# A change to a kernel

A Trainium2 kernel in Tile. Each change is traced through the code before it is run; then its result is given, and at the end why.

## The inputs

From the reference program:

~~~python
D_MODEL = 1024
BATCH = 1
SEQ = 512
DEPTH = 2
MIX_WIDTH = D_MODEL // 2
RET_HEAD_DIM = 128
RET_HEADS = MIX_WIDTH // RET_HEAD_DIM
RET_CHUNK = 128
ROPE_BASE = 10000.0
RWKV_HEAD_DIM = 64
RWKV_HEADS = MIX_WIDTH // RWKV_HEAD_DIM
DECAY_LORA = 64
AAA_LORA = 64
GATE_LORA = 128
CONV_WIDTH = 3
N_BRANCHES = 3
RET_COLS = 4 * MIX_WIDTH
RWKV_COLS = 3 * MIX_WIDTH + DECAY_LORA + AAA_LORA + GATE_LORA
CONV_COLS = 3 * MIX_WIDTH
IN_COLS = RET_COLS + RWKV_COLS + CONV_COLS
N_GROUPS = 4
EXPERTS_PER_GROUP = 8
N_EXPERTS = N_GROUPS * EXPERTS_PER_GROUP
EXPERT_FF = D_MODEL // 2
TOP_K = 2
MOE_BLOCK = 128
NORM_EPS = 1e-6
HEAD_NORM_EPS = 1e-5
RWKV_NORM_EPS = 64e-5
kernel_name = 'hybrid_retention_rwkv7_shortconv_hmoe_block'
F32 = jnp.float32
~~~

The reference program's inputs, by name, type and shape:

~~~text
x: float32 [1, 512, 1024]
c: float32 [1, 1024]
positions: int32 [1, 512]
norm1_g: float32 [2, 1024]
norm2_g: float32 [2, 1024]
final_norm_g: float32 [1024]
w_ada: float32 [2, 1024, 6144]
b_ada: float32 [2, 6144]
w_in: float32 [2, 1024, 5376]
w_gate: float32 [2, 1024, 3072]
b_gate: float32 [2, 3072]
ret_gn_g: float32 [2, 512]
rwkv_mu: float32 [2, 1792]
rwkv_w0: float32 [2, 512]
rwkv_w_lora: float32 [2, 64, 512]
rwkv_a0: float32 [2, 512]
rwkv_a_lora: float32 [2, 64, 512]
rwkv_g_lora: float32 [2, 128, 512]
rwkv_k_k: float32 [2, 512]
rwkv_k_a: float32 [2, 512]
rwkv_r_k: float32 [2, 8, 64]
rwkv_gn_g: float32 [2, 512]
conv_w: float32 [2, 3, 512]
w_branch: float32 [2, 3, 512, 1024]
w_o: float32 [2, 1024, 1024]
w_router_group: float32 [2, 1024, 4]
b_router_group: float32 [2, 4]
w_router_expert: float32 [2, 1024, 32]
b_router_expert: float32 [2, 32]
w_exp_gate: float32 [2, 32, 1024, 512]
w_exp_up: float32 [2, 32, 1024, 512]
w_exp_down: float32 [2, 32, 512, 1024]
~~~

## The kernel

This version passes the check below. Parts that the changes do not touch are left out, as marked.

~~~python
import math
from contextlib import ExitStack
import numpy as np
import concourse.bass as bass
import concourse.tile as tile
from concourse import mybir
F32 = mybir.dt.float32
F32R = mybir.dt.float32r
I32 = mybir.dt.int32
AF = mybir.ActivationFunctionType
OP = mybir.AluOpType
AX = mybir.AxisListType
PSUM = bass.MemoryType.PSUM
D = 1024
S = 512
L = 2
NT = S // 128
KB = D // 128
MW = 512
NE = 32
NG = 4
EG = 8
FF = 512
CAP = 64
RWKV0 = 2048
CONV0 = 2048 + 1792
CDEC = math.exp(-0.5)
BIG = 1.0e30
CW = {}
# ... lines 30 to 32 left out
    parts = {}
# ... lines 34 to 69 left out
CONSTS = _consts()
LG = [math.log1p(-(2.0 ** (-5.0 - h))) for h in range(4)]
VROWS = {}
def _vrows():
    o = 0
    for n, r in (("norm1_g", 8), ("norm2_g", 8), ("b_ada", 48), ("b_gate", 24), ("ret_gn_g", 4), ("rwkv_w0", 4),
                 ("rwkv_a0", 4), ("rwkv_k_k", 4), ("rwkv_k_a", 4), ("rwkv_r_k", 4), ("rwkv_gn_g", 4),
                 ("pad", 12), ("rwkv_mu", 14), ("conv_w", 12)):
        VROWS[n] = (o, r)
        o += r
    return o
NV = _vrows()
MERGE = [(d, i) for d in range(8) for i in (0, 2, 1)]
class Arena:
    count = 0
    def __init__(self, nc, base, start, size, bufs=1):
        self.nc, self.base, self.pos, self.end, self.bufs, self.tags = nc, base, start, start + size, bufs, {}
    def tile(self, shape, dt, tag=None, name=None, bufs=None):
        n = int(np.prod(shape[1:]))
        tag = tag or name
        bufs = bufs or self.bufs
        kind = F32R if dt == F32R else F32
        if tag not in self.tags:
            size = (n + 7) // 8 * 8
            slots = []
            for i in range(bufs):
                Arena.count += 1
                slots.append(self.nc.alloc_sbuf_tensor_at("%s_at%d" % (tag, Arena.count), [128, size], kind,
                                                          offset=self.base + 4 * (self.pos + size * i)).ap())
            self.tags[tag] = [slots, size, kind, 0]
            self.pos += size * bufs
            assert self.pos <= self.end, (tag, self.pos, self.end)
        t = self.tags[tag]
        assert n <= t[1] and bufs == len(t[0]) and kind == t[2], (tag, n, t[1], bufs)
        ap = t[0][t[3] % bufs][:shape[0], :n]
        t[3] += 1
        if dt != kind:
            ap = ap.bitcast(dt)
        if len(shape) > 2:
            names = ["d%d" % i for i in range(len(shape) - 1)]
            ap = ap.rearrange("p (%s) -> p %s" % (" ".join(names), " ".join(names)),
                              **{a: b for a, b in zip(names[1:], shape[2:])})
        return ap
    def __enter__(self):
        return self
    def __exit__(self, *a):
        return False
def _kb(a, b):
    return int(a * 256), int((b - a) * 256)
SB_ALL = 207.75
SB_CP = (0, 15.25)
SB_W = (15.25, 47.25)
SB_HT = (47.25, 79.25)
SB_X = (79.25, 95.25)
SB_MG = (95.25, 111.25)
SB_MT = (111.25, 143.25)
SB_YS = (143.25, 191.25)
SB_YIN = (191.25, 199.25)
SB_MISC = (199.25, 206.5)
SB_FILL = (206.5, 207.75)
SB_RING = tuple(47.25 + 8 * i for i in range(4)) + tuple(143.25 + 8 * i for i in range(6))
SB_LAST = (CW["i2"][0] + 7) // 8 * 8 / 256
SB_RING2 = (15.25, 23.25, 31.25, 191.25)
SB_XG = (39.25, 47.25)
SB_EXTRA = (27.25, 31.25)
SB_WX = (15.25, 19.25, 23.25, 31.25, 35.25, 191.25, 195.25)
AHEAD = 7
SB_MIX = (79.25, 207.75)
class Kern:
    def __init__(self, ctx, tc, I, out, dbg=None):
        self.tc, self.nc, self.I, self.out = tc, tc.nc, I, out
        self.dbg = dbg or {}
        e = ctx.enter_context
        self.base = (self.nc._sbuf_addr_for_side("left") + 31) // 32 * 32
        self.dr = e(tc.tile_pool(name="dr", bufs=1, space=bass.MemoryType.DRAM))
        self.ps = e(tc.tile_pool(name="ps", bufs=1, space=PSUM))
        self.cp = self.area(SB_CP)
        self.wp = self.area(SB_W, 4)
        self.early, self.ready, self.todo = {}, {}, []
        self.xres = self.area(SB_X).tile([128, NT, D], F32, name="x")
    def area(self, at, bufs=1):
        return Arena(self.nc, self.base, *_kb(*at), bufs=bufs)
    def c(self, name):
        o, n = CW[name]
        n1 = CW["i2"][0]
        return self.consts[0][:, o:o + n] if o < n1 else self.consts[1][:, o - n1:o - n1 + n]
    def psum(self, tag="sm"):
        return self.ps.tile([128, 512], F32, tag=tag, name="ps_" + tag, bufs={"mm": 2, "sm": 4, "rt": 2}[tag])
    def rsqrt(self, pool, x, n):
        nc = self.nc
        y = pool.tile([128, n], F32, tag="rsq_y%d" % n, name="rsq_y", bufs=2)
        s = pool.tile([128, n], F32, tag="rsq_s%d" % n, name="rsq_s", bufs=2)
        xh = pool.tile([128, n], F32, tag="rsq_x%d" % n, name="rsq_x", bufs=2)
        nc.vector.tensor_scalar(y.bitcast(I32), x.bitcast(I32), -0.5, float(0x5F3759DF), op0=OP.mult, op1=OP.add)
        nc.vector.tensor_scalar(xh, x, -0.5, None, op0=OP.mult)
        for _ in range(3):
            nc.vector.tensor_tensor(s, y, y, op=OP.mult)
            nc.vector.tensor_tensor(s, s, xh, op=OP.mult)
            nc.vector.scalar_tensor_tensor(y, s, 1.5, y, op0=OP.add, op1=OP.mult)
        return y
    def split(self, hi, lo, src, eng=None):
        nc = self.nc
        nc.scalar.activation(hi, src, AF.Copy)
        (eng or nc.vector).tensor_tensor(lo, src, hi.bitcast(F32), op=OP.subtract)
    def setup(self):
        nc, I = self.nc, self.I
        n0, n1 = CW["before"][0], CW["i2"][0]
        self.consts = [self.cp.tile([128, n], F32, name="consts%d" % i) for i, n in enumerate((n1, CONSTS.shape[1] - n1))]
        self.cv = [self.cp.tile([128, NV], F32, name="cv%d" % l) for l in range(L)]
# ... lines 179 to 181 left out
        self.cosT = self.cp.tile([128, S], F32, name="cosT")
        self.sinT = self.cp.tile([128, S], F32, name="sinT")
        self.scol = self.cp.tile([128, 8], F32, name="scol")
        for l in range(L):
            nc.scalar.dma_start(self.cv[l], I["vecs"][l])
        self.mod = [self.cp.tile([128, 48], F32, name="mod%d" % l) for l in range(L)]
        self.mod_a = [self.cp.tile([128, 8], F32, name="mod_a%d" % i) for i in range(2)]
        dram = lambda shape, name: self.dr.tile(shape, F32, name=name)
# ... lines 190 to 194 left out
    def x_src(self, l):
        return self.I["x"].rearrange("b s d -> (b s) d") if l == 0 else self.x_dram
    def col(self, l, name, i=0, n=1):
        o, r = VROWS[name]
        return self.cv[l][:, o + i:o + i + n]
    def rope_tables(self, pool):
        nc, I = self.nc, self.I
        pi = pool.tile([128, S], I32, name="posi")
        nc.sync.dma_start(pi, I["positions"].rearrange("b s -> (b s)")[None, :].to_broadcast([128, S]))
        a = pool.tile([128, S], F32, name="ang")
        nc.vector.tensor_copy(a, pi)
        nc.vector.tensor_scalar(a, a, self.c("invf"), None, op0=OP.mult)
        n = pool.tile([128, S], F32, name="nturn")
# ... lines 208 to 218 left out
        b = pool.tile([128, S], F32, name="angc")
        m = pool.tile([128, S], F32, name="angm")
# ... lines 221 to 225 left out
    def silu_c(self, pool):
        nc, I = self.nc, self.I
        cT = pool.tile([128, 8], F32, name="cT")
        nc.sync.dma_start(cT, I["c"])
        nc.scalar.activation(self.scol, cT, AF.Silu)
    def ada_load(self, pool, l, pieces):
        res = []
        for p in pieces:
            w = pool.tile([128, 2, 8, 128], F32, tag="w_ada", name="w_ada", bufs=8)
            self.nc.sync.dma_start(w, self.I["w_ada"][l, 2 * p:2 * p + 2].rearrange("b p k c -> p b k c"))
            res.append((p, w))
        return res
    def ada(self, pool, l, loaded):
        nc = self.nc
        rows = []
        for p, w in loaded:
# ... lines 242 to 246 left out
            r = pool.tile([128, 256], F32, tag="ada_rows", name="ada_rows", bufs=2)
# ... lines 248 to 254 left out
    def fill(self, n=1):
        nc = self.nc
        for _ in range(min(n, len(self.todo))):
            l, u = self.todo.pop(0)
            w = self.wp.tile([128, 8, 128], F32, tag="raw", name="w_ada")
            nc.sync.dma_start(w, self.I["w_ada"][l, u])
            nc.gpsimd.tensor_tensor(w, w, self.scol[:, :, None].to_broadcast([128, 8, 128]), op=OP.mult)
            acc = self.fp.tile([128, 128], F32, tag="acc", name="acc", bufs=2)
            nc.vector.tensor_reduce(acc, w.rearrange("p k c -> p c k"), axis=AX.X, op=OP.add)
            pc = self.psum("rt")
            nc.tensor.matmul(pc[:, :1], acc, self.c("ones")[:, :1], start=True, stop=True)
            nc.vector.tensor_tensor(self.mod[l][:, u:u + 1], pc[:, :1], self.col(l, "b_ada", u), op=OP.add)
    def mod_cols(self, l, which):
        nc = self.nc
        g = self.col(l, "norm1_g" if which == 0 else "norm2_g", 0, 8)
        sh = self.mod[l][:, 24 * which:24 * which + 8]
        sc = self.mod[l][:, 24 * which + 8:24 * which + 16]
        a = self.mod_a[which]
        nc.vector.scalar_tensor_tensor(a, sc, 1.0, g, op0=OP.add, op1=OP.mult)
        return a, sh
    def inv_rms(self, pool, ss, n):
        self.nc.vector.tensor_scalar(ss, ss, 1.0 / D, 1e-6, op0=OP.mult, op1=OP.add)
        return self.rsqrt(pool, ss, n)
    def wsplit(self, src, kblocks, eng=None, pool=None, bufs=2):
        nc, pool = self.nc, pool or self.wp
        raw = self.wp.tile([128, 8, 128], F32, tag="raw", name="raw")[:, :kblocks]
        nc.sync.dma_start(raw, src)
        hi = pool.tile([128, 8, 128], F32R, tag="whi", name="whi", bufs=bufs)[:, :kblocks]
        lo = pool.tile([128, 8, 128], F32R, tag="wlo", name="wlo", bufs=bufs)[:, :kblocks]
        self.split(hi, lo, raw, eng)
        return hi, lo
    def mm3(self, ps, w, x, kblocks):
        n, last = 0, 3 * kblocks - 1
        for k in range(kblocks):
            for a, b in ((0, 0), (0, 1), (1, 0)):
                self.nc.tensor.matmul(ps, w[a][:, k], x[b][:, k], start=n == 0, stop=n == last)
                n += 1
    def proj(self, l, name, col0, nblk, eng=None):
        for i in range(nblk):
            at = col0 + i * 128
            ps = self.ready.pop((name, l, at), None)
            if ps is None:
                w = self.early.pop((name, l, at), None) or self.wsplit(self.I[name][l, at // 128], 8, eng)
                ps = self.psum("mm")
                self.mm3(ps, w, self.hT, 8)
            yield ps
    def norm1(self, l):
# ... lines 302 to 305 left out
        hT = self.hT = (ht.tile([128, 8, S], F32R, name="hTh"), ht.tile([128, 8, S], F32R, name="hTl"))
        first = [RWKV0 + o for o in (3 * MW, 3 * MW + 128, MW, MW + 128)]
        w_in = lambda at: self.I["w_in"][l, at // 128]
        if l == 0:
# ... lines 310 to 317 left out
            ss = np_.tile([128, NT], F32, name="ss")
            for t in range(NT):
                junk = np_.tile([128, D], F32, tag="junk", name="junk")
# ... lines 321 to 330 left out
        R = np_.tile([128, S], F32, name="R")
        nc.scalar.activation(R, pr, AF.Copy)
        a, b = self.mod_a[0], self.mod[l][:, :8]
        def turned(k):
            pt = self.psum()
            for t in range(NT):
                nc.tensor.transpose(pt[:, t * 128:(t + 1) * 128], x[:, t, k * 128:(k + 1) * 128], c("ident"))
            return pt
        def parts(k, h):
            nc.scalar.activation(hT[0][:, k], h, AF.Identity, bias=b[:, k:k + 1])
            if k % 2:
                nc.scalar.activation(h, h, AF.Identity, bias=b[:, k:k + 1])
                nc.gpsimd.tensor_tensor(hT[1][:, k], h, hT[0][:, k].bitcast(F32), op=OP.subtract)
            else:
                nc.vector.scalar_tensor_tensor(hT[1][:, k], h, b[:, k:k + 1], hT[0][:, k].bitcast(F32),
                                               op0=OP.add, op1=OP.subtract)
        if l:
            self.mod_cols(l, 0)
            for k in range(8):
                h = np_.tile([128, S], F32, tag="h", name="h", bufs=4)
# ... lines 351 to 353 left out
        xr = np_.tile([128, 8, S], F32, name="xr")
# ... lines 355 to 357 left out
        for u in range(5):
# ... lines 359 to 365 left out
            for k in (2 * u, 2 * u + 1) if u < 4 else ():
                nc.vector.scalar_tensor_tensor(a[:, k:k + 1], self.mod[0][:, 8 + k:9 + k], 1.0, self.col(0, "norm1_g", k),
                                               op0=OP.add, op1=OP.mult)
                h = np_.tile([128, S], F32, tag="h", name="h", bufs=2)
# ... lines 370 to 374 left out
    def ss_rows(self, pool, ssx):
        ss = pool.tile([128, NT], F32, name="ss")
        self.nc.vector.tensor_tensor(ss, ssx[:, 0], ssx[:, 1], op=OP.add)
        return ss
    def dense(self, l):
# ... lines 380 to 382 left out
        def area(n, at=None, bufs=1):
            nonlocal o
            a = o if at is None else at
            o = max(o, a + n)
            return self.area((a, a + n), bufs)
# ... lines 388 to 404 left out
        self.hb = self.fp.tile([128, 24], F32, name="hb")
# ... lines 406 to 414 left out
    def put(self, i, b, y):
        self.nc.sync.dma_start(self.yd[i][b * 128:(b + 1) * 128], y)
    def ret(self, l, pool, between):
        nc, c = self.nc, self.c
        b2 = lambda tag: pool.tile([128, S], F32, tag=tag, name=tag)
        def blk(o, h):
            ps = next(self.proj(l, "w_in", o * MW + h * 128, 1, nc.gpsimd))
            self.fill()
            return ps
        A, B, C, Dt, E, F, G, H = "rA rB rC rD rE rF rG rH".split()
        for h in range(4):
# ... lines 426 to 492 left out
            gn = pool.tile([128, 1], F32, tag="gn", name="gn", bufs=2)
# ... lines 494 to 496 left out
    def head_norm(self, pool, out, cen, sq, ps, n, w, eps):
        nc = self.nc
        m = pool.tile([128, n], F32, tag="hn_m%d" % n, name="hn_m", bufs=2)
        nc.vector.tensor_reduce(m, ps, axis=AX.X, op=OP.add)
        nc.vector.tensor_scalar(m, m, 1.0 / w, None, op0=OP.mult)
        nc.vector.tensor_tensor(cen, ps, m[:, :, None].to_broadcast([128, n, w]), op=OP.subtract)
        nc.scalar.activation(sq, cen, AF.Square)
        v = pool.tile([128, n], F32, tag="hn_v%d" % n, name="hn_v", bufs=2)
        nc.vector.tensor_reduce(v, sq, axis=AX.X, op=OP.add)
        nc.vector.tensor_scalar(v, v, 1.0 / w, eps, op0=OP.mult, op1=OP.add)
        r = self.rsqrt(pool, v, n)
        nc.vector.tensor_tensor(out, cen, r[:, :, None].to_broadcast([128, n, w]), op=OP.mult)
    def conv(self, l, pool):
        nc = self.nc
        def blk(o, b):
            ps = next(self.proj(l, "w_in", CONV0 + o * MW + b * 128, 1, nc.gpsimd))
            self.fill()
            return ps
        for b in range(4):
            u, o = [pool.tile([128, S], F32, tag=t, name=t) for t in ("cA", "cB")]
# ... lines 517 to 530 left out
    def shifted(self, l, ps, blk, o):
        nc = self.nc
        mu = self.col(l, "rwkv_mu", blk)
        nc.scalar.activation(o, ps, AF.Copy, scale=self.omu[:, blk:blk + 1])
        nc.vector.scalar_tensor_tensor(o[:, 1:], ps[:, :S - 1], mu, o[:, 1:], op0=OP.mult, op1=OP.add)
        return o
    def rwkv(self, l, rw):
        nc, c, I = self.nc, self.c, self.I
        sm, b2p = rw["sm"], rw["b2"]
        b2 = lambda tag, bufs=1: b2p.tile([128, S], F32, tag=tag, name=tag, bufs=bufs)
        self.omu = sm.tile([128, 14], F32, name="omu")
        nc.vector.tensor_scalar(self.omu, self.col(l, "rwkv_mu", 0, 14), -1.0, 1.0, op0=OP.mult, op1=OP.add)
        half = sm.tile([128, 16], F32, name="halfc")
# ... lines 544 to 556 left out
        self.tts = rw["tts"].tile([128, 16, 64], F32, name="tts")
# ... lines 558 to 561 left out
    def rwkv_half(self, l, hf, rw, b2, half, wal, gl, wa, gd):
        nc, c, I = self.nc, self.c, self.I
        tts, sm = self.tts, rw["sm"]
        Lt = rw["lt"].tile([128, 4, 8, 64], F32, name="Lt")
        X = rw["x"].tile([128, 4, 8, 128], F32, name="X")
        WV = rw["wv"].tile([128, 4, 8, 128], F32, name="WV")
# ... lines 568 to 576 left out
        for b in range(2):
# ... lines 578 to 581 left out
            sg = ek.tile([128, 8, 65], F32, tag="e0", name="sg")
# ... lines 583 to 585 left out
            Lc = ek.tile([128, 8, 65], F32, tag="e1", name="Lc")
            nc.vector.tensor_tensor_scan(Lc.rearrange("p c t -> p (c t)"), c("scan"), sg.rearrange("p c t -> p (c t)"),
                                         0.0, op0=OP.mult, op1=OP.add)
            dd = sm.tile([128, 8], F32, tag="dd", name="dd", bufs=2)
            nc.vector.tensor_tensor(dd, Lc[:, :, 64], Lc[:, :, 32], op=OP.subtract)
            nc.vector.tensor_tensor(dd[:, :7], dd[:, :7], Lc[:, 1:, 32], op=OP.add)
            Dm = ek.tile([128, 8, 65], F32, tag="e2", name="Dm")
            nc.vector.tensor_tensor(Dm, Lc, Lc[:, :, 32:33].to_broadcast([128, 8, 65]), op=OP.subtract)
            E = ek.tile([128, 8, 65], F32, tag="e3", name="E")
# ... lines 595 to 611 left out
            rn = sm.tile([128, 8], F32, tag="rn", name="rn", bufs=2)
# ... lines 613 to 622 left out
            KR = rw["kr"].tile([128, 3, S], F32, tag="KR", name="KR", bufs=2)
            KRs.append(KR)
            Kb = ek.tile([128, 4, 2, 2, 64], F32, tag="Kb", name="Kb")
# ... lines 626 to 635 left out
            rk = sm.tile([128, 128], F32, tag="rk", name="rk", bufs=1)
# ... lines 637 to 686 left out
        P = pt_.tile([64, 32, 32], F32, tag="P", name="P")
        T = pt_.tile([64, 32, 32], F32, tag="T", name="T")
        tmp = pt_.tile([64, 32 * 32], F32, tag="tmp", name="tmp")
# ... lines 690 to 698 left out
        TT = pt_.tile([64, 32, 32], F32, tag="P", name="TT")
# ... lines 700 to 702 left out
        TA = b2("Ei").rearrange("p (n s) -> p n s", s=32)
# ... lines 704 to 733 left out
        GQ = rw["gq"].tile([128, 2, 8, 128], F32, name="GQ")
# ... lines 735 to 747 left out
        H = hsp.tile([128, 2, 8, 64], F32, name="H")
# ... lines 749 to 755 left out
        SS = hsp.tile([128, 8, 2, 64], F32, name="SS")
# ... lines 757 to 764 left out
        YN = hsp.tile([128, 2, 4, 2, 64], F32, name="YN")
# ... lines 766 to 789 left out
    def gate(self, l, mg, d, i, eng=None):
        ps, = self.proj(l, "w_gate", i * D + d * 128, 1, eng)
        self.fill()
        tg = mg.tile([128, S], F32, tag="b2", name="b2")
        self.nc.scalar.activation(tg, ps, AF.Tanh, scale=0.5, bias=self.hb[:, i * 8 + d:i * 8 + d + 1])
        return tg
    def merge(self, l, mg, gates):
        nc, I, c = self.nc, self.I, self.c
        mt, ys, yi = self.area(SB_MT), self.area(SB_YS), self.area(SB_YIN)
        ms_ = self.misc = self.area(SB_MISC)
        b2 = lambda: mg.tile([128, S], F32, tag="b2", name="b2")
# ... lines 801 to 804 left out
        wrt = ms_.tile([128, 8, NG + NE], F32, name="wrt")
        nc.scalar.dma_start(wrt, I["w_router"][l])
        brt = ms_.tile([1, NG + NE], F32, name="brt")
        nc.scalar.dma_start(brt, I["b_router"][l][None, :])
        yS = []
        for i in (0, 2, 1):
            hi = ys.tile([128, 4, S], F32R, name="yh%d" % i)
            lo = ys.tile([128, 4, S], F32R, name="yl%d" % i)
            y = yi.tile([128, 4, S], F32, name="yin")
# ... lines 814 to 818 left out
        mT = (mt.tile([128, 8, S], F32R, name="mTh"), mt.tile([128, 8, S], F32R, name="mTl"))
# ... lines 820 to 838 left out
        cb = ms_.tile([128, NG + NE], F32, name="cb")
# ... lines 840 to 843 left out
        def spread(out, col, scale=1.0):
            n = out.shape[1]
            dg = op_.tile([128, 256], F32, tag="dg", name="dg", bufs=2)[:, :n].rearrange("p (k e) -> p k e", e=128)
            nc.vector.tensor_tensor(dg, c("ident")[:, None, :].to_broadcast([128, n // 128, 128]),
                                    self.mod[l][:, col:col + n // 128][:, :, None].to_broadcast([128, n // 128, 128]),
                                    op=OP.mult)
            pg = self.psum()[:, :n]
            nc.tensor.matmul(pg, c("ones"), dg.rearrange("p k e -> p (k e)"), start=True, stop=True)
            nc.scalar.activation(out, pg, AF.Copy, scale=scale)
        g2b = ms_.tile([128, D], F32, name="g2b")
        ss = ms_.tile([128, 4, NT], F32, name="ss")
        raw = ms_.tile([128, NT, NG + NE], F32, name="rawlg")
        nc.vector.memset(raw, 0.0)
        def turn(q, t):
            pt = self.psum()[:, :256]
            for j in range(2):
                nc.tensor.transpose(pt[:, j * 128:(j + 1) * 128], x[:, t, q * 256 + j * 128:q * 256 + (j + 1) * 128], c("ident"))
            xT = op_.tile([128, 256], F32, tag="xT", name="xT", bufs=2)
            nc.scalar.activation(xT, pt, AF.Copy)
            return q, t, xT
        def logits(q, t, xT):
            pl = self.psum()[:, :NG + NE]
            for j in range(2):
                nc.tensor.matmul(pl, xT[:, j * 128:(j + 1) * 128], wrt[:, 2 * q + j], start=j == 0, stop=j == 1)
            nc.vector.tensor_tensor(raw[:, t], raw[:, t], pl, op=OP.add)
        new, turned = [], []
        def behind(n):
            while len(turned) > n:
                logits(*turned.pop(0))
            while len(new) > n:
                turned.append(turn(*new.pop(0)))
        for q in range(4):
            hi, lo = (places[q % 2].tile([128, 8, 256], F32R, tag=n, name=n) for n in ("oh", "ol"))
            for j in range(2):
                w = self.wp.tile([128, 8, 128], F32, tag="raw", name="raw")
# ... lines 879 to 881 left out
            g1b = op_.tile([128, 256], F32, tag="g1b", name="g1b", bufs=2)
            spread(g1b, 16 + 2 * q, 0.5)
            spread(g2b[:, q * 256:(q + 1) * 256], 40 + 2 * q)
            for t in range(NT):
# ... lines 886 to 894 left out
                u = op_.tile([128, 256], F32, tag="u", name="u", bufs=2)
# ... lines 896 to 906 left out
        self.rawlg, self.cb, self.g2b = raw, cb, g2b
        if "xm" in self.dbg:
            nc.sync.dma_start(self.dbg["xm"].rearrange("(t p) d -> p t d", p=128), x)
    def moe(self, l):
        nc, I, c = self.nc, self.I, self.c
        ms_, x, r = self.misc, self.xres, self.r2
        a, b = self.mod_a[1], self.mod[l][:, 24:32]
        mt = self.area(SB_MT)
        xh = mt.tile([128, NT, D], F32R, name="xh")
        xl = mt.tile([128, NT, D], F32R, name="xl")
        rp = self.area((SB_MG[0] + 9, SB_MG[1]))
        lg = ms_.tile([128, NT, NG + NE], F32, name="lg")
        for t in range(NT):
            nc.vector.scalar_tensor_tensor(lg[:, t], self.rawlg[:, t], r[:, t:t + 1], self.cb, op0=OP.mult, op1=OP.add)
        pos, late = self.route(self.area(SB_FILL), rp, lg)
        xs, cut = self.area(SB_XG, 2), D - 256
        for t in range(NT):
            xr = xs.tile([128, D], F32, tag="xr", name="xr")
            nc.scalar.activation(xr, x[:, t], AF.Copy, scale=r[:, t:t + 1])
            nc.scalar.activation(xh[:, t], x[:, t], AF.Copy, scale=r[:, t:t + 1])
            nc.gpsimd.tensor_tensor(xl[:, t, :cut], xr[:, :cut], xh[:, t, :cut].bitcast(F32), op=OP.subtract)
        mp = self.mp = self.area(SB_MG)
        self.xgp = self.area(SB_XG)
        self.loaded, self.l = {}, l
        self.ring = [self.area((o, o + 8)) for o in SB_RING + SB_RING2 + ((SB_LAST,) if l == L - 1 else ())]
        self.env = (l, x, a, b, self.g2b, xh, xl)
        self.order = []
        for e in range(0, NE, 2):
            self.order += [(e + j, i) for j in range(2) for i in range(4)]
            self.order += [(e + j, i) for i in (4, 5) for j in range(2)]
        self.nload = self.slot = 0
        half = len(self.order) // 2
        self.narrow = range(half - 8, half + AHEAD)
        up = lambda e: lambda k: self.weight(e, k // 2)[:, k % 2]
        for g in range(8):
            oh = mp.tile([128, NT, 4, CAP], F32R, tag="oh", name="oh")
            for t in range(NT):
                nc.vector.tensor_tensor(oh[:, t], c("iota64")[:, None, :].to_broadcast([128, 4, CAP]),
                                        pos[:, t, 4 * g:4 * g + 4][:, :, None].to_broadcast([128, 4, CAP]), op=OP.is_equal)
            if g == 0:
                for t in range(NT):
                    nc.vector.scalar_tensor_tensor(xl[:, t, cut:], x[:, t, cut:], r[:, t:t + 1],
                                                   xh[:, t, cut:].bitcast(F32), op0=OP.mult, op1=OP.subtract)
            xg = self.gather(oh.rearrange("p t e s -> p t (e s)"), 4 * CAP)
            for q in range(2):
                hT = []
                es = [4 * g + 2 * q + j for j in range(2)]
                for j in range(2):
                    o = (2 * q + j) * CAP
                    hT.append(self.expert_up(lambda k, o=o: xg(k)[:, o:o + CAP], up(es[j])))
                    if not es[j]:
                        wt, nxt, cum = late()
                ohp = oh[:, :, 2 * q:2 * q + 2].rearrange("p t e s -> p t (e s)")
                wcol = [[wt[:, t, es[j]:es[j] + 1] for t in range(NT)] for j in range(2)]
                if g == 3 and q == 1:
                    plans = self.extra_plan(pos, wt, nxt, cum)
                self.expert_down(hT, lambda j, f, es=es: self.weight(es[j], 4 + f // 2)[:, f % 2], ohp, wcol,
                                 last=g == 7 and q == 1)
            if g == 3:
                while self.nload < self.narrow[-1] + 1:
                    self.fetch()
                self.extra(*plans)
        if "x" in self.dbg:
            nc.sync.dma_start(self.dbg["x"].rearrange("(t p) d -> p t d", p=128), x)
        if l == L - 1:
            self.final(x)
        else:
            for t in range(NT):
                nc.scalar.dma_start(self.x_dram[t * 128:(t + 1) * 128], x[:, t])
    def fetch(self):
        nc, I, l = self.nc, self.I, self.l
        n = len(SB_RING) if self.nload in self.narrow else len(self.ring)
        ring = self.ring[self.slot % n]
        self.slot = (self.slot % n + 1) % n
        e, part = self.order[self.nload]
        self.nload += 1
        t = ring.tile([128, 2048], F32, tag="w", name="w")
        nc.sync.dma_start(t, I["w_exp"][l, e, part])
        if part < 4:
            t = t.rearrange("p (k u f) -> p k u f", u=2, f=FF)
        else:
            t = t.rearrange("p (k d) -> p k d", d=D)
        self.loaded[e, part] = t
    def weight(self, e, part):
        while (e, part) not in self.loaded:
            self.fetch()
        return self.loaded[e, part]
    def route(self, op, rp, lg):
# ... lines 995 to 997 left out
        def small(n):
            num[0] += 1
            return rp.tile([128, NT] + n, F32, tag="r%d" % num[0], name="rt")
# ... lines 1001 to 1004 left out
        def first_max(v, m, n, desc, o):
            top = small([m // NT])
            nc.vector.tensor_reduce(flat(top), v, axis=AX.X, op=OP.max)
            d = desc[:, None, :].to_broadcast([128, m, n])
            tt(o, v, on(flat(top), m, n), op=OP.is_equal)
            tt(o, o, d, op=OP.mult)
            i = small([m // NT])
            nc.vector.tensor_reduce(flat(i), o, axis=AX.X, op=OP.max)
            tt(o, d, on(flat(i), m, n), op=OP.is_equal)
            return top
        M = NT * NG
        v1, v2, o1, o2, oh = [small([NE]) for _ in range(5)]
# ... lines 1017 to 1026 left out
        tt(oh, o1, o2, op=OP.add)
        pr = self.psum()[:, :NT * NE].rearrange("p (t e) -> p t e", e=NE)
        nc.tensor.matmul(flat(pr), c("before"), flat(oh), start=True, stop=False)
# ... lines 1030 to 1032 left out
        pos = op.tile([128, NT, NE], F32, name="pos")
        nc.vector.scalar_tensor_tensor(pos, pr, 1.0, oh, op0=OP.add, op1=OP.mult)
        ts(pos, pos, -1.0, None, op0=OP.add)
        def late():
            ex = small([NG])
            tt(ex, lgg, on(flat(gm), NT, NG), op=OP.subtract)
            nc.scalar.activation(ex, ex, AF.Exp)
            pg = small([1])
            nc.vector.tensor_reduce(flat(pg), ex, axis=AX.X, op=OP.add)
            nc.vector.reciprocal(pg, pg)
            w2, w1 = small([NG]), small([NG])
            tt(w2, m2, m1, op=OP.subtract)
            nc.scalar.activation(w2, w2, AF.Exp)
            ts(w1, w2, 1.0, None, op0=OP.add)
            nc.vector.reciprocal(w1, w1)
            tt(w1, w1, pg.to_broadcast([128, NT, NG]), op=OP.mult)
            tt(w2, w2, w1, op=OP.mult)
            wt = op.tile([128, NT, NE], F32, name="wt")
            tt(v3(wt), v3(o1), on(flat(w1), M, EG), op=OP.mult)
            tt(v3(v2), v3(o2), on(flat(w2), M, EG), op=OP.mult)
            tt(wt, wt, v2, op=OP.add)
            pc = self.psum()[:, :NE]
            for u in range(NT):
                nc.tensor.matmul(pc, c("ones"), oh[:, u], start=u == 0, stop=u == NT - 1)
            cnt = small([EG])
            cnt = flat(cnt)
            nc.vector.tensor_copy(cnt, pc)
            nxt = op.tile([128, NE], F32, name="nxt")
            ts(nxt, cnt, float(CAP), None, op0=OP.is_gt)
            for m in range(2, S // CAP):
                nc.vector.scalar_tensor_tensor(nxt, cnt, float(CAP * m), nxt, op0=OP.is_gt, op1=OP.add)
            cum = op.tile([128, NE], F32, name="cum")
            nc.vector.tensor_tensor_scan(cum, c("ones")[:, :NE], nxt, 0.0, op0=OP.mult, op1=OP.add)
            return wt, nxt, cum
        return pos, late
    def gather(self, oh, n):
        nc = self.nc
        l, x, a, b, g2b, xh, xl = self.env
        xg = self.xgp.tile([128, 8, 4 * CAP], F32, tag="xg", name="xg")[:, :, :n]
        made = [0]
        def part(k):
            pg = self.psum()[:, :n]
            po = pg.rearrange("p (a s) -> p a s", s=oh.shape[-1])
            i = 0
            for t in range(NT):
                for src in (xh, xl):
                    nc.tensor.matmul(po if len(oh.shape) == 4 else pg, src[:, t, k * 128:(k + 1) * 128], oh[:, t], start=i == 0, stop=i == 7)
                    i += 1
            nc.scalar.activation(xg[:, k], pg, AF.Identity, scale=a[:, k:k + 1], bias=b[:, k:k + 1])
        def get(k):
            while made[0] < min(8, k + 3):
                part(made[0])
                made[0] += 1
            return xg[:, k]
        return get
    def expert_up(self, xg, wgu):
        nc, c, mp = self.nc, self.c, self.mp
        ph = self.psum("mm")
        for k in range(8):
            for j in range(2):
                nc.tensor.matmul(ph[64 * j:64 * j + 64].rearrange("p (u f) -> p u f", u=2), xg(k),
                                 wgu(k)[:, :, 256 * j:256 * j + 256], start=k == 0, stop=k == 7)
        h = mp.tile([128, 256], F32, tag="h", name="h")
        nc.scalar.activation(h, ph[:, :256], AF.Silu)
        nc.vector.tensor_tensor(h, h, ph[:, 256:], op=OP.mult)
        pt = self.psum()[:, :256]
        for q in range(2):
            nc.tensor.transpose(pt[:, q * 128:(q + 1) * 128], h[:, q * 128:(q + 1) * 128], c("ident"))
        hT = mp.tile([128, 2, 2, CAP], F32, tag="hT", name="hT", bufs=3)
        nc.scalar.activation(hT.rearrange("p q j s -> p (q j s)"), pt, AF.Copy)
        return hT
    def expert_down(self, hT, wd, oh, wcol, last=False):
        nc, c, mp = self.nc, self.c, self.mp
        l, x, a, b, g2b, xh, xl = self.env
        ohT = mp.tile([128, S], F32R, tag="ohT", name="ohT")
        pt = self.psum()
        for t in range(NT):
            nc.tensor.transpose(pt[:, t * 128:(t + 1) * 128], oh[:, t].bitcast(F32), c("ident"))
        nc.scalar.activation(ohT, pt, AF.Copy)
        pw = self.psum()
        for j in range(2):
            for t in range(NT):
                nc.tensor.matmul(pw[64 * j:64 * j + 64, :1], oh[:, t, 64 * j:64 * j + 64].bitcast(F32), wcol[j][t],
                                 start=t == 0, stop=t == 3)
        ws = self.misc.tile([128, 1], F32, tag="ws", name="ws", bufs=2)
        nc.vector.tensor_copy(ws, pw[:, :1])
        pys = [self.psum("rt") for _ in range(2)]
        for f in range(4):
            for n in range(2):
                for j in range(2):
                    nc.tensor.matmul(pys[n][64 * j:64 * j + 64], hT[j][:, f % 2, f // 2], wd(j, f)[:, 512 * n:512 * n + 512],
                                     start=f == 0, stop=f == 3)
        if last:
            mp = self.area((SB_YIN[0] - 8, SB_YIN[1]))
            self.ssx = self.misc.tile([128, 2, NT], F32, name="ssx")
        def scaled(n):
            y = mp.tile([128, 512], F32, tag="y", name="y")
            nc.vector.scalar_tensor_tensor(y, pys[n], ws, g2b[:, n * 512:(n + 1) * 512], op0=OP.mult, op1=OP.mult)
            yh = mp.tile([128, 512], F32R, tag="yh", name="yh", bufs=1 + last)
            yl = mp.tile([128, 512], F32R, tag="yl", name="yl", bufs=1 + last)
            self.split(yh, yl, y)
            return yh, yl
        def back(n, t, yh, yl):
            px = self.psum()
            nc.tensor.matmul(px, ohT[:, t * 128:(t + 1) * 128], yh, start=True, stop=False)
            nc.tensor.matmul(px, ohT[:, t * 128:(t + 1) * 128], yl, start=False, stop=True)
            xs = x[:, t, n * 512:(n + 1) * 512]
            nc.vector.tensor_tensor(xs, xs, px, op=OP.add)
            if last:
                nc.scalar.activation(px, xs, AF.Square, accum_out=self.ssx[:, n, t:t + 1])
        if last:
            ys = [scaled(n) for n in range(2)]
            for t in range(NT):
                for n in range(2):
                    back(n, t, *ys[n])
        else:
            for n in range(2):
                y = scaled(n)
                for t in range(NT):
                    back(n, t, *y)
    def extra_plan(self, pos, wt, nxt, cum):
        nc, c = self.nc, self.c
        sp = self.area(SB_EXTRA)
        cur = sp.tile([128, 1], F32, name="cur")
        nc.vector.memset(cur, 0.0)
        ni = sp.tile([128, 2], I32, name="ni")
        nc.vector.tensor_copy(ni[:, 0:1], cum[:, NE - 1:NE])
        lo, sel, b0 = (sp.tile([128, NE], F32, name=n) for n in ("lo", "sel", "b0"))
        ev = sp.tile([128, 2], F32, name="ev")
        wq, pq, wn = (sp.tile([128, NT], F32, name=n) for n in ("wq", "pq", "wn"))
        tmp = [sp.tile([128, NT, NE], F32, name="tmp" + n) for n in "ab"]
        oh = sp.tile([128, NT, 2 * CAP], F32R, name="ohx")
        nc.vector.tensor_scalar(oh, c("before")[:, None, :].to_broadcast([128, NT, 2 * CAP]), 0.0, None, op0=OP.mult)
        nc.vector.tensor_tensor(lo, cum, nxt, op=OP.subtract)
        def plan():
            nc.vector.tensor_scalar(sel, lo, cur, None, op0=OP.is_le)
            nc.vector.tensor_scalar(b0, cum, cur, None, op0=OP.is_gt)
            nc.vector.tensor_tensor(sel, sel, b0, op=OP.mult)
            nc.vector.tensor_tensor(b0, sel, c("desc32"), op=OP.mult)
            nc.vector.tensor_reduce(ev[:, 0:1], b0, axis=AX.X, op=OP.add)
            nc.vector.tensor_scalar(ev[:, 0:1], ev[:, 0:1], -1.0, float(NE), op0=OP.mult, op1=OP.add)
            nc.vector.tensor_scalar(ev[:, 0:1], ev[:, 0:1], float(NE - 1), None, op0=OP.min)
            nc.vector.tensor_copy(ni[:, 1:2], ev[:, 0:1])
            nc.vector.tensor_tensor(b0, sel, lo, op=OP.mult)
            nc.vector.tensor_reduce(ev[:, 1:2], b0, axis=AX.X, op=OP.add)
            nc.vector.tensor_tensor(ev[:, 1:2], cur, ev[:, 1:2], op=OP.subtract)
            nc.vector.tensor_scalar(ev[:, 1:2], ev[:, 1:2], 1.0, float(CAP), op0=OP.add, op1=OP.mult)
            sb = sel[:, None, :].to_broadcast([128, NT, NE])
            nc.vector.tensor_tensor(tmp[0], wt, sb, op=OP.mult)
            nc.vector.tensor_reduce(wn, tmp[0], axis=AX.X, op=OP.add)
            nc.vector.tensor_tensor(tmp[1], pos, sb, op=OP.mult)
            nc.vector.tensor_reduce(pq, tmp[1], axis=AX.X, op=OP.add)
            nc.vector.tensor_scalar(pq, pq, ev[:, 1:2], None, op0=OP.subtract)
            nc.vector.tensor_scalar(cur, cur, 1.0, None, op0=OP.add)
        def begin():
            nc.vector.tensor_tensor(oh[:, :, :CAP], c("iota64")[:, None, :].to_broadcast([128, NT, CAP]),
                                    pq[:, :, None].to_broadcast([128, NT, CAP]), op=OP.is_equal)
            nc.vector.tensor_copy(wq, wn)
            return oh, wq
        plan()
        return ni, plan, begin
    def extra(self, ni, plan, begin):
        tc, nc, I, l = self.tc, self.nc, self.I, self.l
        nv = nc.values_load(ni[0:1, 0:1], min_val=0, max_val=2 * S // CAP)
        with tc.For_i(0, nv, 1):
            ex = nc.sync.value_load(ni[0:1, 1:2], min_val=0, max_val=NE - 1)
            at = I["w_exp"][l][bass.ds(ex, 1)].rearrange("a i p w -> (a i p) w")
            places = [self.area((o, o + 4)) for o in SB_WX]
            made = {}
            def load(i):
                if i not in made:
                    t = places[i % len(places)].tile([128, D], F32, tag="wx", name="wx")
                    nc.sync.dma_start(t, at[i // 2 * 128:i // 2 * 128 + 128, i % 2 * D:i % 2 * D + D])
                    made[i] = t
                return made[i]
            oh, wq = begin()
            xg = self.gather(oh[:, :, None, :].to_broadcast([128, NT, 2, 2 * CAP]), 4 * CAP)
            xg(7)
            hT = self.expert_up(lambda k: xg(k)[:, :CAP], lambda k: load(k).rearrange("p (u f) -> p u f", u=2))
            plan()
            wcol = [wq[:, t:t + 1] for t in range(NT)]
            self.expert_down([hT, hT], lambda j, f: load(8 + f), oh, [wcol, wcol])
    def final(self, x):
        nc, I = self.nc, self.I
        mp = self.area((SB_MG[0], SB_MT[1]))
        fg = mp.tile([128, D], F32, name="fg")
        nc.scalar.dma_start(fg, I["final_norm_g"][None, :].to_broadcast([128, D]))
        out = self.out.rearrange("b s d -> (b s) d")
        for t0, n in ((0, NT - 1), (NT - 1, 1)):
            ss = mp.tile([128, n], F32, name="ss%d" % n)
            nc.vector.tensor_tensor(ss, self.ssx[:, 0, t0:t0 + n], self.ssx[:, 1, t0:t0 + n], op=OP.add)
            r = self.inv_rms(mp, ss, n)
            for t in range(n):
                o = mp.tile([128, D], F32, tag="fo", name="fo", bufs=4)
                nc.vector.scalar_tensor_tensor(o, x[:, t0 + t], r[:, t:t + 1], fg, op0=OP.mult, op1=OP.mult)
                nc.sync.dma_start(out[(t0 + t) * 128:(t0 + t + 1) * 128], o)
_INS = ["x", "c", "positions", "norm1_g", "norm2_g", "final_norm_g", "w_ada", "b_ada", "w_in", "w_gate", "b_gate",
# ... lines 1230 to 1232 left out
def layout(inputs):
    a = {n: np.asarray(inputs[n]) for n in _INS}
    def blocks(w):
        s = w.shape
        w = w.reshape(s[:-2] + (s[-2] // 128, 128, s[-1] // 128, 128))
        n = w.ndim
        return w.transpose(tuple(range(n - 4)) + (n - 2, n - 3, n - 4, n - 1))
    rows = []
    for n in VROWS:
        o, r = VROWS[n]
        rows.append(np.zeros((L, r, 128), np.float32) if n == "pad" else a[n].reshape(L, r, 128))
    res = {n: a[n] for n in ("x", "positions", "final_norm_g", "rwkv_g_lora")}
    for n in ("w_ada", "w_in", "w_gate", "w_branch", "w_o"):
# ... lines 1246 to 1258 left out
def body(tc, I, out, dbg=None):
    with ExitStack() as ctx:
        k = Kern(ctx, tc, I, out, dbg)
        k.setup()
        for l in range(L):
            k.dense(l)
            k.moe(l)
def kernel(**inputs):
# ... lines 1267 to 1270 left out
    for n, a in layout(inputs).items():
        arrays["in_%s_dram" % n] = a
        I[n] = nc.dram_tensor("in_%s_dram" % n, a.shape, mybir.dt.from_np(a.dtype), kind="ExternalInput").ap()
    out = nc.dram_tensor("out_0_dram", (1, S, D), F32, kind="ExternalOutput").ap()
# ... lines 1275 to 1279 left out
~~~

## The check

Each version is built for the chip and then run in the instruction-level simulator with its race detector on. The run must end, and the outputs must be finite and agree with the reference within bounds. A version can fail by a data race, a semaphore race, a deadlock, NaN or inf, wrong values, a read of memory that it has not written, or a refusal by the build. The simulator fills memory that was never written with NaN and refuses most reads of bytes that still belong to an earlier tile. Tile gives a tile its slot at its first write; tiles of one tag take their slots in the order in which the code first writes them, while other ready work may be reordered; a deadlock over slots is found when the kernel is built.

## Change 1, to the kernel above

~~~diff
--- before.py
+++ after.py
@@ -127,12 +127,13 @@
 SB_YIN = (191.25, 199.25)
 SB_MISC = (199.25, 206.5)
 SB_FILL = (206.5, 207.75)
-SB_RING = tuple(47.25 + 8 * i for i in range(4)) + tuple(143.25 + 8 * i for i in range(6))
+SB_RING = tuple(47.25 + 8 * i for i in range(4)) + tuple(143.25 + 8 * i for i in range(5))
+SB_PARTS = (183.25, 199.25)
 SB_LAST = (CW["i2"][0] + 7) // 8 * 8 / 256
-SB_RING2 = (15.25, 23.25, 31.25, 191.25)
+SB_RING2 = (15.25, 23.25, 31.25)
 SB_XG = (39.25, 47.25)
 SB_EXTRA = (27.25, 31.25)
-SB_WX = (15.25, 19.25, 23.25, 31.25, 35.25, 191.25, 195.25)
+SB_WX = (15.25, 19.25, 23.25, 31.25, 35.25)
 AHEAD = 7
 SB_MIX = (79.25, 207.75)
 class Kern:
@@ -937,35 +938,45 @@
         self.nload = self.slot = 0
         half = len(self.order) // 2
         self.narrow = range(half - 8, half + AHEAD)
-        up = lambda e: lambda k: self.weight(e, k // 2)[:, k % 2]
-        for g in range(8):
-            oh = mp.tile([128, NT, 4, CAP], F32R, tag="oh", name="oh")
+        self.parts = self.area(SB_PARTS)
+        self.ssx = ms_.tile([128, 2, NT], F32, name="ssx")
+        up = lambda e, xg, o: self.expert_up(lambda k: xg(k)[:, o:o + CAP], lambda k: self.weight(e, k // 2)[:, k % 2])
+        def slots(g):
+            oh = mp.tile([128, NT, 4, CAP], F32R, tag="oh", name="oh", bufs=2)
             for t in range(NT):
                 nc.vector.tensor_tensor(oh[:, t], c("iota64")[:, None, :].to_broadcast([128, 4, CAP]),
                                         pos[:, t, 4 * g:4 * g + 4][:, :, None].to_broadcast([128, 4, CAP]), op=OP.is_equal)
-            if g == 0:
-                for t in range(NT):
-                    nc.vector.scalar_tensor_tensor(xl[:, t, cut:], x[:, t, cut:], r[:, t:t + 1],
-                                                   xh[:, t, cut:].bitcast(F32), op0=OP.mult, op1=OP.subtract)
-            xg = self.gather(oh.rearrange("p t e s -> p t (e s)"), 4 * CAP)
+            return oh
+        late_xl = lambda: [nc.vector.scalar_tensor_tensor(xl[:, t, cut:], x[:, t, cut:], r[:, t:t + 1],
+                                                          xh[:, t, cut:].bitcast(F32), op0=OP.mult, op1=OP.subtract)
+                           for t in range(NT)]
+        oh = slots(0)
+        late_xl()
+        xg = self.gather(oh.rearrange("p t e s -> p t (e s)"), 4 * CAP)
+        for g in range(8):
+            nxt_oh = slots(g + 1) if g < 7 else None
+            done = []
             for q in range(2):
+                es = [4 * g + 2 * q + j for j in range(2)]
                 hT = []
-                es = [4 * g + 2 * q + j for j in range(2)]
                 for j in range(2):
-                    o = (2 * q + j) * CAP
-                    hT.append(self.expert_up(lambda k, o=o: xg(k)[:, o:o + CAP], up(es[j])))
+                    hT.append(up(es[j], xg, (2 * q + j) * CAP))
                     if not es[j]:
                         wt, nxt, cum = late()
                 ohp = oh[:, :, 2 * q:2 * q + 2].rearrange("p t e s -> p t (e s)")
                 wcol = [[wt[:, t, es[j]:es[j] + 1] for t in range(NT)] for j in range(2)]
                 if g == 3 and q == 1:
                     plans = self.extra_plan(pos, wt, nxt, cum)
-                self.expert_down(hT, lambda j, f, es=es: self.weight(es[j], 4 + f // 2)[:, f % 2], ohp, wcol,
-                                 last=g == 7 and q == 1)
+                done.append(self.expert_down(hT, lambda j, f, es=es: self.weight(es[j], 4 + f // 2)[:, f % 2], ohp, wcol))
+            oh = nxt_oh
+            if g not in (3, 7):
+                xg = self.gather(oh.rearrange("p t e s -> p t (e s)"), 4 * CAP, 8)
+            self.back(done, g == 7)
             if g == 3:
                 while self.nload < self.narrow[-1] + 1:
                     self.fetch()
                 self.extra(*plans)
+                xg = self.gather(oh.rearrange("p t e s -> p t (e s)"), 4 * CAP, 8)
         if "x" in self.dbg:
             nc.sync.dma_start(self.dbg["x"].rearrange("(t p) d -> p t d", p=128), x)
         if l == L - 1:
@@ -1065,7 +1076,7 @@
             nc.vector.tensor_tensor_scan(cum, c("ones")[:, :NE], nxt, 0.0, op0=OP.mult, op1=OP.add)
             return wt, nxt, cum
         return pos, late
-    def gather(self, oh, n):
+    def gather(self, oh, n, ahead=3):
         nc = self.nc
         l, x, a, b, g2b, xh, xl = self.env
         xg = self.xgp.tile([128, 8, 4 * CAP], F32, tag="xg", name="xg")[:, :, :n]
@@ -1080,10 +1091,11 @@
                     i += 1
             nc.scalar.activation(xg[:, k], pg, AF.Identity, scale=a[:, k:k + 1], bias=b[:, k:k + 1])
         def get(k):
-            while made[0] < min(8, k + 3):
+            while made[0] < min(8, k + ahead):
                 part(made[0])
                 made[0] += 1
             return xg[:, k]
+        get(0)
         return get
     def expert_up(self, xg, wgu):
         nc, c, mp = self.nc, self.c, self.mp
@@ -1101,10 +1113,10 @@
         hT = mp.tile([128, 2, 2, CAP], F32, tag="hT", name="hT", bufs=3)
         nc.scalar.activation(hT.rearrange("p q j s -> p (q j s)"), pt, AF.Copy)
         return hT
-    def expert_down(self, hT, wd, oh, wcol, last=False):
+    def expert_down(self, hT, wd, oh, wcol):
         nc, c, mp = self.nc, self.c, self.mp
         l, x, a, b, g2b, xh, xl = self.env
-        ohT = mp.tile([128, S], F32R, tag="ohT", name="ohT")
+        ohT = mp.tile([128, S], F32R, tag="ohT", name="ohT", bufs=2)
         pt = self.psum()
         for t in range(NT):
             nc.tensor.transpose(pt[:, t * 128:(t + 1) * 128], oh[:, t].bitcast(F32), c("ident"))
@@ -1122,34 +1134,29 @@
                 for j in range(2):
                     nc.tensor.matmul(pys[n][64 * j:64 * j + 64], hT[j][:, f % 2, f // 2], wd(j, f)[:, 512 * n:512 * n + 512],
                                      start=f == 0, stop=f == 3)
-        if last:
-            mp = self.area((SB_YIN[0] - 8, SB_YIN[1]))
-            self.ssx = self.misc.tile([128, 2, NT], F32, name="ssx")
-        def scaled(n):
-            y = mp.tile([128, 512], F32, tag="y", name="y")
-            nc.vector.scalar_tensor_tensor(y, pys[n], ws, g2b[:, n * 512:(n + 1) * 512], op0=OP.mult, op1=OP.mult)
-            yh = mp.tile([128, 512], F32R, tag="yh", name="yh", bufs=1 + last)
-            yl = mp.tile([128, 512], F32R, tag="yl", name="yl", bufs=1 + last)
-            self.split(yh, yl, y)
-            return yh, yl
-        def back(n, t, yh, yl):
-            px = self.psum()
-            nc.tensor.matmul(px, ohT[:, t * 128:(t + 1) * 128], yh, start=True, stop=False)
-            nc.tensor.matmul(px, ohT[:, t * 128:(t + 1) * 128], yl, start=False, stop=True)
-            xs = x[:, t, n * 512:(n + 1) * 512]
-            nc.vector.tensor_tensor(xs, xs, px, op=OP.add)
-            if last:
-                nc.scalar.activation(px, xs, AF.Square, accum_out=self.ssx[:, n, t:t + 1])
-        if last:
-            ys = [scaled(n) for n in range(2)]
-            for t in range(NT):
-                for n in range(2):
-                    back(n, t, *ys[n])
-        else:
+        ys = []
+        for n in range(2):
+            yh, yl = (self.parts.tile([128, 512], F32R, tag=tag, name=tag, bufs=4) for tag in ("yh", "yl"))
+            y = pys[n]
+            nc.vector.scalar_tensor_tensor(y, y, ws, g2b[:, n * 512:(n + 1) * 512], op0=OP.mult, op1=OP.mult)
+            nc.scalar.activation(yh, y, AF.Copy)
+            nc.vector.tensor_tensor(yl, y, yh.bitcast(F32), op=OP.subtract)
+            ys.append((yh, yl))
+        return ohT, ys
+    def back(self, done, last=False):
+        nc, x = self.nc, self.env[1]
+        for t in range(NT):
             for n in range(2):
-                y = scaled(n)
-                for t in range(NT):
-                    back(n, t, *y)
+                px = self.psum()
+                i = 0
+                for ohT, ys in done:
+                    for y in ys[n]:
+                        nc.tensor.matmul(px, ohT[:, t * 128:(t + 1) * 128], y, start=i == 0, stop=i == 2 * len(done) - 1)
+                        i += 1
+                xs = x[:, t, n * 512:(n + 1) * 512]
+                nc.vector.tensor_tensor(xs, xs, px, op=OP.add)
+                if last:
+                    nc.scalar.activation(px, xs, AF.Square, accum_out=self.ssx[:, n, t:t + 1])
     def extra_plan(self, pos, wt, nxt, cum):
         nc, c = self.nc, self.c
         sp = self.area(SB_EXTRA)
@@ -1211,7 +1218,7 @@
             hT = self.expert_up(lambda k: xg(k)[:, :CAP], lambda k: load(k).rearrange("p (u f) -> p u f", u=2))
             plan()
             wcol = [wq[:, t:t + 1] for t in range(NT)]
-            self.expert_down([hT, hT], lambda j, f: load(8 + f), oh, [wcol, wcol])
+            self.back([self.expert_down([hT, hT], lambda j, f: load(8 + f), oh, [wcol, wcol])])
     def final(self, x):
         nc, I = self.nc, self.I
         mp = self.area((SB_MG[0], SB_MT[1]))
~~~

### Trace

1. The diff, hunk by hunk.
- Address constants: `SB_RING` keeps nine slots, `SB_RING2` three, `SB_WX` five; the new `SB_PARTS = (183.25, 199.25)`.
- `moe`: `self.parts` and `self.ssx` are created early; `oh` becomes `bufs=2`; `slots(g + 1)` runs at the start of group g; the next gather is issued before `self.back(done, g == 7)`.
- `gather`: `ahead` parameter, and `get(0)` at once.
- `expert_down`: `ohT` becomes `bufs=2`; `y` is scaled in place in PSUM tag `rt`; `yh`/`yl` move to `parts` with four buffers.
- `back`: new method, one PSUM group per (t, n) over all of `done`.
- `extra`: the call is wrapped in `self.back([...])`.

2. Do the ring and parts regions collide? `SB_RING` ends at 143.25 + 40 = 183.25, where `SB_PARTS` starts. `SB_RING2` covers 15.25 to 39.25, and `SB_XG` starts at 39.25. The old 191.25 entries are gone from both `SB_RING2` and `SB_WX`. `SB_PARTS` is 16 KiB = 4096 floats; `yh` and `yl` take 4 x 512 each, 4096 in all, so the assert in `Arena.tile` holds exactly.

3. Does the narrow window still keep the extra loop's places free? `order` has 32 x 6 = 192 entries, half = 96, narrow = 88 to 102. Those loads use only `len(SB_RING)` = 9 slots. Before the loop, loads 96 to 102 are pending, seven in nine slots, none in 15.25 to 39.25. Loads 84 to 87 are the up weights of expert 14, consumed before `extra_plan` writes `SB_EXTRA`. This closes. The five `SB_WX` places are taken again in consumption order, each load after the read it replaces.

4. Does `mp` still fit? `SB_MG` is 16 KiB = 4096 floats. In order of first call: `oh` 2 x 1024 at floats 0 to 2048; `h` 256 at 2048 to 2304; `hT` 3 x 256 at 2304 to 3072; `ohT` 2 x 512 at 3072 to 4096. The total is 4096, so the build has room.

5. What else lives in those bytes? `rp = self.area((SB_MG[0] + 9, SB_MG[1]))` starts 9 x 256 = 2304 floats into the same region. That is exactly the start of `hT` slot 0. Before the change, `oh` 0 to 1024, `h` 1024 to 1280 and `hT` 1280 to 2048 lay wholly below 2304, and `ohT` at 2048 to 2560 was first taken only after `late()`. Are the `rp` bytes dead when `hT` is first written now? `late()` runs inside the j loop: `hT.append(up(es[j], xg, ...))` and then, `if not es[j]`, `wt, nxt, cum = late()`. So the first `hT` comes before `late()`.

6. Which `rp` tiles are in floats 0 to 256 of that arena? `small` gives each call a new tag, placed in call order. The first call printed as executed is `v1, v2, o1, o2, oh = [small([NE]) for _ in range(5)]`, each NT x NE = 128 floats. Lines 995-997 precede `small` itself, so none can call it; 1001-1004 are left out, but the names otherwise unaccounted for (`nc`, `c`, `num`, `tt`, `ts`, `lgg`, `flat`, `on`, `v3`) are helpers or slices that fill seven lines. So v1 is at 0 to 128, v2 at 128 to 256, o1 at 256 to 384, o2 at 384 to 512. An unseen allocation there would shift which tile is hit, if any.

7. Trace of group 0, q = 0. `up(0, ...)` ends with the ScalarE copy writing all 256 floats of `hT` slot 0, over v1 and v2. Then `late()` executes `tt(v3(v2), v3(o2), on(flat(w2), M, EG), op=OP.mult)`, which writes 128 floats at `rp` 128 to 256: the second half of `hT` slot 0. `tt(wt, wt, v2, op=OP.add)` reads its own fresh v2, so `wt` is right. Then `up(1, ...)` writes `hT` slot 1 over o1 and o2, after `late()` has used them.

8. Who reads slot 0 afterwards? `expert_down` runs `nc.tensor.matmul(pys[n][...], hT[j][:, f % 2, f // 2], ...)` for f = 0 to 3. The tile is `[128, 2, 2, CAP]`, so `f % 2 == 1` takes floats 128 to 256. For expert 0, f = 1 and f = 3 read v2: zeros and routing weights in place of hidden activations. Half of expert 0's hidden features are replaced, and no line rewrites them between.

9. Is it a race? The two names share bytes, and this code relies throughout on overlapping arenas being ordered by address. Kept in program order, write `hT`, write v2, read `hT` is fully ordered and finite; it delivers the wrong bytes. All bytes are written, so no NaN arises. Slot 0 is later refilled for the fourth expert; `late()` is called once per layer, so expert 0 is hit once in each layer.

10. Remaining places. Operands: `scalar_tensor_tensor(y, y, ws, g2b...)` has one PSUM tensor input, `yl` reads `y` from PSUM and `yh` from SBUF; the output to PSUM is fp32. The Trainium skill's PSUM page allows one PSUM tensor input per VectorE instruction and 4-byte writes, so both are legal.

11. `back`: `done` holds two entries, each n gives two tiles, so i runs 0 to 3 and `stop` falls at 3. In `extra`, one entry, `stop` at 1. One px per bank, so no group shares a bank. Four `yh` and four `yl` per group fill the buffers, and `back` reads them before group g + 1 rewrites.

12. `xg` has one slot: the next gather follows both `up` pairs of the group in program order. At g = 3 it is deferred until after `extra`, which uses the same slot; at g = 7 it is skipped. `oh` slot parity: `slots(g + 1)` takes the other slot, and group g's last `oh` reads precede `slots(g + 2)`. `self.ssx` is only moved earlier, same size.

13. Weighing. Space, operands and loop bookkeeping close. The fault in steps 5 to 8 holds on every ordered schedule: expert 0's hidden tile is half overwritten by `late()`'s v2. Expert 0 serves up to CAP tokens in its main pass in each layer, and those rows lose half of an expert's contribution. The forecast is finite output that disagrees with the reference; a race report is the less likely alternative.

Verdict before the run: it gives wrong values (chance of passing: 6 in 100).

### Result

The version read memory that it had not written, or went out of bounds.

~~~text
RuntimeError: Attempt to read data for sbuf tensor hT_at201_5808 (id: 206) accessed memory that's potentially conflicting with
  - r2_at178_5628 (line 97, 
~~~

## Trying a fix

Steps 5 to 8 found it: hT_at201_5808, id 206, is expert 0's `hT` slot, and r2_at178_5628, belonging to line 97, is likely v2 at `rp` floats 128 to 256. The message is cut there. `rp` must begin above that slot, at float 2560.

~~~diff
--- before.py
+++ after.py
@@ -916,5 +916,5 @@
         xh = mt.tile([128, NT, D], F32R, name="xh")
         xl = mt.tile([128, NT, D], F32R, name="xl")
-        rp = self.area((SB_MG[0] + 9, SB_MG[1]))
+        rp = self.area((SB_MG[0] + 10, SB_MG[1]))
         lg = ms_.tile([128, NT, NG + NE], F32, name="lg")
         for t in range(NT):
~~~

`hT` slot 0 ends at float 2560, where `rp` now starts. Its other slots and `ohT` are first written after `late()`. The 6 KiB left hold 1536 floats; the five wide tiles take 640 and the printed rest is small, so the left-out calls likely fit, and `Arena.tile` asserts otherwise. The ring, parts and PSUM counts recount cleanly; a fault hidden behind this one is the main remaining risk. Chance of passing: 86 in 100.

The patched version passed the check.

The pass confirms that starting `rp` at float 2560 cures the fault and that the left-out `small` calls fit; the patched version was not run on a chip. It gives up 1 KiB of `rp` and no overlap. The later `hT` slots still share `rp` bytes, but are written after `late()`. "`rp` must begin above that slot, at float 2560" is too strong: placing `hT` elsewhere would also do. That `v2` is the second `small` tile rested on left-out lines.

## Why change 1 failed

The check states the deciding rule: it refuses most reads of bytes that still belong to an earlier tile. Program order between the two writes is no help, because the later write leaves the bytes with the other tile. In the first kernel `hT` lay at 1280 to 2048, wholly below `rp`.

By the code's own order a chip would be harmed: half of expert 0's hidden features are overwritten in each layer.

The trace in hindsight. Steps 5 to 8 reached the cause, and their numbers hold. Step 9 says: "Kept in program order, write `hT`, write v2, read `hT` is fully ordered and finite; it delivers the wrong bytes. All bytes are written, so no NaN arises." The order and the written bytes hold, but in this check the read delivers nothing, because it is refused. The step weighed only a race, NaN and wrong values, and assumed the simulator would run on to the comparison. Yet `alloc_sbuf_tensor_at` makes separate tensors over the same bytes, so the matmul of step 8 is refused before any output exists. Step 13 carried the error into its forecast of finite, wrong output and never ranked a refused read. The trace named no second fault, and the patched version showed none.

To carry over. When a change adds buffers to a hand-placed arena, recompute every later tag's offset against arenas overlaid on it, and check which tile wrote each byte last before a read. If another tile did, this check refuses most such reads, before values are compared.
